# A change to a kernel

A Trainium2 kernel in Tile. Each change is traced through the code before it is run; then its result is given, and at the end why.

## The inputs

From the reference program:

~~~python
D_MODEL = 1024
BATCH = 1
SEQ = 256
DEPTH = 1
GRID_W = 64
CTX_LEN = 256
N_MIXERS = 2
N_CONV_LAYERS = (DEPTH + N_MIXERS - 1) // N_MIXERS
N_DELTA_LAYERS = DEPTH // N_MIXERS
CONV_WIDTH = 31
DN_HEADS = 8
DN_HEAD_DIM = D_MODEL // DN_HEADS
DN_SHORT_CONV = 5
DN_CHUNK = 64
N_DIRS = 2
DN_QKV = 3 * D_MODEL
DN_IN = 4 * D_MODEL + 2 * N_DIRS * DN_HEADS
FFN_HIDDEN = 4 * D_MODEL
EPS = 1e-6
DEPTH_2 = 2
BLOCK_Q = 128
MLA_HEADS = 6
MLA_Q_LORA = 384
MLA_KV_LORA = 256
MLA_NOPE = 64
MLA_ROPE = 32
MLA_V = 64
ROPE_THETA = 10000.0
DSA_HEADS = 5
DSA_DIM = 64
IDX_HEADS = 8
IDX_DIM = 64
DSA_TOPK = 256
SB_HEADS = 5
SB_DIM = 64
REL_BUCKETS = 32
REL_MAX_DIST = 128
D_FF = -(-8 * D_MODEL // (3 * 256)) * 256
PLE_DIM = 256
MIX_WIDTH = MLA_HEADS * MLA_V + DSA_HEADS * DSA_DIM + SB_HEADS * SB_DIM
D_IN = sum(IN_SPLITS)
_drawn_inputs = setup_inputs
def setup_inputs(seed=0):
    out = dict(first_inputs(seed))
    for name, value in second_inputs(seed + 1).items():
        if name != "x":
            out[name + "_2"] = value
    return out
def setup_inputs(seed=0):
    import zlib
    import numpy as np
    out = dict(_drawn_inputs(seed))
    spreads = {}
    factors = {'norm1_g': 5.307,
     'norm2_g': 3.363,
     'conv_b_pw1': 5.529,
     'conv_b_dw': 3.539,
     'conv_ln_g': 4.745,
     'conv_ln_b': 5.328,
     'conv_b_pw2': 4.036,
     'mla_q_norm_2': 7.229,
     'mla_kv_norm_2': 3.897,
     'ple_norm_2': 4.545}
    for name, (base, spread) in spreads.items():
        noise = np.random.default_rng([zlib.crc32(name.encode()), seed]).standard_normal(out[name].shape)
        drawn = base * np.exp(spread * noise) if base else spread * noise
        out[name] = __import__('jax').numpy.asarray(drawn.astype(out[name].dtype))
    for name, factor in factors.items():
        out[name] = (out[name] * factor).astype(out[name].dtype)
    return out
~~~

## The kernel

This version passes the check below. Parts that the changes do not touch are left out, as marked.

~~~python
import math
from contextlib import ExitStack
import numpy as np
import concourse.bass as bass
import concourse.tile as tile
from concourse import mybir
from concourse._compat import with_exitstack
F32 = mybir.dt.float32
F32R = mybir.dt.float32r
AF = mybir.ActivationFunctionType
ALU = mybir.AluOpType
AX = mybir.AxisListType
P = 128
T = 256
D = 1024
KB = D // P
TAPS = 31
SEG = 64
NSEG = T // SEG
PADW = SEG + TAPS - 1
NHID = 4096 // P
NFF = 2816 // P
# ... lines 23 to 29 stand in the diff
LAYERS = 2
CONV_DVE = [0, 2, 3, 5, 6]
CONV_POOL = [1, 4]
CONV_PE = [(7, TAPS), (6, 21)]
CONV_TAKEN = {k: n for k, n in CONV_PE if n < TAPS}
_QUARTERS = [(piece, c, kh) for piece in (4, 3, 2, 5) for c in range(2) for kh in range(2)]
PW1_MODS = {2 * n + 1: _QUARTERS[n] for n in range(8)}
CONV_MODS = _QUARTERS[8:14]
def _plan():
    plan = []
    def mod(piece, c, kh):
        plan.append((("mod", piece, c, kh), 2048, False))
    def mats(name, layer, n):
        for i in range(n):
            plan.append(((name, layer, i), 1024, True))
    for piece, c in ((1, 0), (0, 0), (1, 1), (0, 1)):
        for kh in range(2):
            mod(piece, c, kh)
    for i in range(16):
        plan.append((("pw1", 0, i), 1024, True))
        if i in PW1_MODS:
            mod(*PW1_MODS[i])
    for q in CONV_MODS + _QUARTERS[14:]:
        mod(*q)
    mats("pw2", 0, 8)
    for half in range(2):
        mats("w1", half, 16)
        mats("w2", half, 16)
# ... lines 58 to 69 stand in the diff
        mats("dn", l, 22)
        mats("pg", l, 8)
    return plan
def _groups(plan):
    groups, i = [], 0
    while i < len(plan):
        n = 1
        if plan[i][2] and i + 1 < len(plan) and plan[i + 1][2] and plan[i][1] + plan[i + 1][1] <= 2048:
            n = 2
        groups.append(list(range(i, i + n)))
        i += n
    return groups
PLAN = _plan()
GROUPS = _groups(PLAN)
_OFF = np.concatenate([[0], np.cumsum([384, 256, 32, 320, 64, 64, 512, 64, 8, 320, 320, 320])])
CQ, CKV, KR, DQ, DK, DV, IQ, IK, IW, SQ, SK, SV = [int(o) for o in _OFF[:-1]]
# ... lines 86 to 100 stand in the diff
def _uq_cols():
    cols = []
    for h in range(6):
        b = 96 * h
        cols += _r(b, 96) + _r(b + 80, 16) + _r(b + 64, 16)
    return cols
UQ_COLS = _uq_cols()
UK_COLS = [128 * h + i for h in range(6) for i in range(64)]
UV_COLS = [128 * h + 64 + i for h in range(6) for i in range(64)]
def _rows(w):
    k, m = w.shape
    return w.reshape(k // P, P, m).transpose(1, 0, 2)
def _tiled(w):
    k, m = w.shape
    return w.reshape(k // P, P, m // P, P).transpose(1, 2, 0, 3).reshape(P, -1)
# ... lines 116 to 121 left out
def _flat_stream(a):
    parts = {}
    def cut(name, l, arr, width):
        for i in range(arr.shape[1] // width):
            parts[(name, l, i)] = arr[:, i * width : (i + 1) * width]
# ... lines 127 to 132 left out
    pw1 = a["conv_w_pw1"][0].reshape(D, 2, KB, P)[:, ::-1].transpose(0, 2, 1, 3).reshape(D, 2 * D)
    cut("pw1", 0, _tiled(pw1), 1024)
    cut("pw2", 0, _mixed(a["conv_w_pw2"][0], PW2_EARLY, PW2_LATE), 1024)
    for half in range(2):
        w1 = a["mlp_w1"][0][:, half * 2048 : (half + 1) * 2048]
        if half == 0:
            w1 = np.concatenate([_mixed(w1[:, :D], ALL_K, []), _tiled(w1[:, D:])], axis=1)
        else:
            w1 = _tiled(w1)
        cut("w1", half, w1, 1024)
        cut("w2", half, _tiled(a["mlp_w2"][0][half * 2048 : (half + 1) * 2048]), 1024)
# ... lines 144 to 151 stand in the diff
        cut("ukv", l, both, 768)
        cut("pp", l, _tiled(a["w_ple_proj_2"][l]), 1024)
        cut("wo", l, _mixed(a["w_o_2"][l], WO_EARLY, WO_LATE), 1024)
        gu = np.stack([_tiled(a["w_gate_2"][l]).reshape(P, NFF, 1024), _tiled(a["w_up_2"][l]).reshape(P, NFF, 1024)], axis=2)
        cut("gu", l, gu.reshape(P, -1), 1024)
        cut("dn", l, _tiled(a["w_down_2"][l]), 1024)
        cut("pg", l, _tiled(a["w_ple_gate_2"][l]), 1024)
    out = []
    for g in GROUPS:
        blk = np.concatenate([parts[PLAN[i][0]] for i in g], axis=1)
        assert blk.shape == (P, sum(PLAN[i][1] for i in g))
        out.append(np.ascontiguousarray(blk).reshape(-1))
    return np.concatenate(out)
def _vec_layout():
    off, pos = {}, 0
    for name, n in (
        ("c", 8), ("b_mod", 48), ("norm1_g", 8), ("norm2_g", 8), ("final_g", 8), ("b_pw1", 16),
        ("b_dw", 8), ("ln_g", 8), ("ln_b", 8), ("b_pw2", 8), ("attn_norm", 16), ("ffn_norm", 16),
        ("ple_norm", 16), ("final_norm", 8), ("q_norm", 6), ("kv_norm", 4), ("rel", 5), ("w_dw", 8 * TAPS),
# ... lines 171 to 175 left out
def _vectors(a):
# ... lines 177 to 182 left out
    got = {
        "c": cols(a["c"]), "b_mod": cols(a["b_mod"]), "norm1_g": cols(a["norm1_g"]),
        "norm2_g": cols(a["norm2_g"]), "final_g": cols(a["final_g"]), "b_pw1": cols(a["conv_b_pw1"]),
# ... lines 186 to 188 left out
        "q_norm": cols(a["mla_q_norm_2"]), "kv_norm": cols(a["mla_kv_norm_2"]), "rel": rel, "w_dw": wdw,
# ... lines 190 to 192 left out
def _const_layout():
    off, pos = {}, 0
    for name, n in (
        ("ident", 128), ("ones", 128), ("ntri", 128), ("nones", 128), ("strict", 128), ("sneg", 128),
        ("cmask", 384), ("cs", 256), ("hot", 384),
# ... lines 198 to 202 left out
def _constants():
# ... lines 204 to 211 left out
    cmask = np.concatenate([diag, np.zeros((P, P)), diag], axis=1)
# ... lines 213 to 222 left out
    got = {
        "ident": ident, "ones": ones, "ntri": ntri, "nones": -ones, "strict": strict, "sneg": sneg,
        "cmask": cmask, "cs": cs, "hot": hot,
# ... lines 226 to 228 left out
class Weights:
    def __init__(self, nc, raw_pool, split_pool, stream, whole):
# ... lines 231 to 235 left out
        for g, idx in enumerate(GROUPS):
            self.goff.append(off)
# ... lines 238 to 242 left out
        self.raw = {}
# ... lines 244 to 247 left out
        self.at = 0
        self.paused = False
    def _raw(self, i):
        g, pos = self.group_of[i]
        if g not in self.raw:
            w = sum(PLAN[j][1] for j in GROUPS[g])
            if PLAN[i][2] or i < 8:
                t = self.raw_pool.tile([P, 2048], F32, tag="raw", name=f"raw{g}")
# ... lines 256 to 261 left out
    def load(self, upto):
        while self.next_load <= min(upto, len(PLAN) - 1):
            self.parts[self.next_load] = self._raw(self.next_load)
            self.next_load += 1
    def hi(self, upto):
        self.load(upto)
        while self.next_split <= min(upto, len(PLAN) - 1):
            i = self.next_split
            if PLAN[i][2]:
                raw = self.parts.pop(i)
                hi = self.split_pool.tile([P, 1024], F32R, tag="hi", name=f"hi{i}")
                self.nc.scalar.copy(hi[:, : PLAN[i][1]], raw)
                self.half[i] = (raw, hi)
            self.next_split += 1
    def rest(self, upto):
        for i in sorted(self.half):
            if i <= upto:
                raw, hi = self.half.pop(i)
                w = PLAN[i][1]
                lo = self.split_pool.tile([P, 1024], F32R, tag="lo", name=f"lo{i}")
                self.nc.vector.tensor_sub(lo[:, :w], raw, hi[:, :w])
                self.parts[i] = (hi, lo)
    def _look(self, i):
        n = LOOK
        while n and i + 1 < self.limit:
# ... lines 287 to 289 left out
    def ahead(self, hi=False):
        if self.paused:
            return
        if hi:
            self.hi(self._look(self.at - 1))
        self.rest(self._look(self.at - 1))
    def get(self, key):
        i = self.at
        assert PLAN[i][0] == key, (PLAN[i][0], key)
        if self.paused and PLAN[i][2]:
            assert i in self.parts
        elif PLAN[i][2]:
            self.hi(self._look(i))
            self.rest(i)
        else:
            self.load(i + (4 if PLAN[i - 1][0][0] == "mod" and i > 8 else LOOK))
        self.at += 1
        return self.parts.pop(i)
@with_exitstack
def tile_conformer_then_mixer(ctx: ExitStack, tc: tile.TileContext, stream, xT, pT, vec, con, out):
# ... lines 310 to 312 left out
    rawp = ctx.enter_context(tc.tile_pool(name="rawp", bufs=3))
    spp = ctx.enter_context(tc.tile_pool(name="spp", bufs=LOOK + 1))
    xsp = ctx.enter_context(tc.tile_pool(name="xsp", bufs=2))
    tp = ctx.enter_context(tc.tile_pool(name="tp", bufs=2))
    big = ctx.enter_context(tc.tile_pool(name="big", bufs=1))
    dram = ctx.enter_context(tc.tile_pool(name="dram", bufs=1, space=bass.MemoryType.DRAM))
    pp_ = ctx.enter_context(tc.tile_pool(name="pp_", bufs=8, space=bass.MemoryType.PSUM))
    def bank(name):
        return pp_.tile([P, 512], F32, tag="b", name=name)
# ... lines 322 to 328 left out
    def whole(g):
        n = len(wholes)
        wholes.append(g)
        if n % 5 >= 2 and n >= 8:
            return rawp.tile([P, 2048], F32, tag="raw", name=f"raw{g}")
        if (n + (n < 8)) % 2 == 0:
            return cp.tile([P, 2048], F32, tag="pp", name=f"raw{g}")
        return xsp.tile([P, 2048], F32, tag="cx", name=f"raw{g}", bufs=1)
    W = Weights(nc, rawp, spp, stream, whole)
    W.limit = [key for key, _, _ in PLAN].index(("pw2", 0, 0))
    def V(name, i=0, n=None):
        off, cnt = VEC[name]
        return vecs[:, off + i : off + i + (n if n is not None else cnt - i)]
    def C(name):
        off, cnt = CON[name]
        return cons[:, off : off + cnt]
    ident, ones = C("ident"), C("ones")
    epst = cp.tile([P, 1], F32, name="epst")
    nc.vector.memset(epst, EPS)
    bg = []
    def slot():
        for g in list(bg):
            try:
                next(g)
            except StopIteration:
                bg.remove(g)
    def drain():
        while bg:
            slot()
    def ln_exp():
        nc.scalar.preload_act_table_set("natural_log_exp_and_others")
    def rsqrt_(dst, src, scale):
        n = src.shape[0]
        nc.scalar.activation(dst, src, AF.Ln, bias=epst[:n], scale=scale)
        nc.scalar.activation(dst, dst, AF.Exp, scale=-0.5)
    def split(xs, k, src):
        nc.scalar.copy(xs[:, k, :T], src)
        nc.vector.tensor_sub(xs[:, k, T:], src, xs[:, k, :T])
    def split_scaled(xs, k, src, g):
        nc.scalar.activation(xs[:, k, :T], src, AF.Copy, scale=g)
        nc.vector.scalar_tensor_tensor(xs[:, k, T:], src, g, xs[:, k, :T], ALU.mult, ALU.subtract)
    def square_add(acc, src, first, scale=None, tag="sq"):
        if first:
            if scale is None:
                nc.scalar.activation(acc, src, AF.Square)
            else:
                nc.scalar.activation(acc, src, AF.Square, scale=scale)
            return
        s = tp.tile([P, T], F32, tag="sq", name="sq", bufs=2)
        if scale is None:
            nc.scalar.activation(s, src, AF.Square)
        else:
            nc.scalar.activation(s, src, AF.Square, scale=scale)
        nc.gpsimd.tensor_add(acc, acc, s)
    def col_sum(src):
        ps = bank("cs_ps")
        nc.tensor.matmul(ps[:, :T], ones, src, start=True, stop=True)
        return ps[:, :T]
    def sum_split(acc, last):
        ps = bank("cs_ps")
# ... lines 389 to 391 left out
    def tok_sum(src):
        ps = bank("ts_ps")
        for t in range(2):
            nc.tensor.matmul(ps[:, t : t + 1], src[:, t * P : (t + 1) * P], ones[:, 0:1], start=True, stop=True)
        return ps[:, :2]
    def mm3(ps, hi, lo, xs, k, first, last):
        nc.tensor.matmul(ps, hi, xs[:, k, :T], start=first, stop=False)
        nc.tensor.matmul(ps, lo, xs[:, k, :T], start=False, stop=False)
        nc.tensor.matmul(ps, hi, xs[:, k, T:], start=False, stop=last)
    def gemm(name, l, n_chunks, xs, nk, evac, m0=0, i0=0, per=1024, after=None):
        state = {"m": m0, "k": 0, "ps": None}
        due = []
        for i in range(n_chunks):
            hi, lo = W.get((name, l, i0 + i))
            done = []
            for b in range(per // P):
                if state["k"] == 0:
                    state["ps"] = bank("g_ps")[:, :T]
                k = state["k"]
                s = slice(b * P, (b + 1) * P)
                mm3(state["ps"], hi[:, s], lo[:, s], xs, k, k == 0, k == nk - 1)
                state["k"] += 1
                if state["k"] == nk:
                    done.append((state["m"], state["ps"]))
                    state["m"] += 1
                    state["k"] = 0
            for d in due:
                evac(*d)
            due = done
            if i == n_chunks - 1:
                for d in due:
                    evac(*d)
            W.ahead()
            slot()
            if after is not None:
                after(i)
    class Mixed:
        def __init__(self, name, l, xs, early, late, evac):
            self.name, self.l, self.xs, self.early, self.late, self.evac = name, l, xs, early, late, evac
# ... lines 431 to 434 left out
        def _mm(self, hi, lo, b, m, k, first, last):
            ps, s, xs = self.out(m), slice(b * P, (b + 1) * P), self.xs
            kw = dict(skip_group_check=True)
            nc.tensor.matmul(ps, hi[:, s], xs[:, k, :T], start=first and m < 4, stop=False, **kw)
            nc.tensor.matmul(ps, lo[:, s], xs[:, k, :T], start=False, stop=False, **kw)
            nc.tensor.matmul(ps, hi[:, s], xs[:, k, T:], start=False, stop=last, **kw)
        def step(self):
            if self.banks is None:
                self.banks = [bank("mx_ps") for _ in range(4)]
            hi, lo = W.get((self.name, self.l, self.i))
            k = self.early[self.i]
            last = self.i == len(self.early) - 1 and not self.late
            for m in range(8):
                self._mm(hi, lo, m, m, k, self.i == 0, last)
            W.ahead()
            self.i += 1
        def finish(self):
            nl, b = len(self.late), 0
            for m in range(8):
                for j, k in enumerate(self.late):
                    if b % 8 == 0:
                        hi, lo = W.get((self.name, self.l, self.i))
                        self.i += 1
                    self._mm(hi, lo, b % 8, m, k, False, j == nl - 1)
                    b += 1
                self.evac(m, self.out(m))
                if m < KB - 2:
                    W.ahead()
    cz = cp.tile([P, KB, 32], F32, name="cz")
    nc.vector.memset(cz, 0.0)
    nc.scalar.activation(cz[:, :, 0], V("c"), AF.Silu)
# ... lines 466 to 504 left out
    xs = xsp.tile([P, KB, 512], F32R, tag="xs", name="xs_h1")
    diag_b = xsp.tile([P, KB, 512], F32, tag="xs", name="diag_b").rearrange("p k (j c) -> p (k j) c", c=P)
# ... lines 507 to 580 left out
        while k in CONV_TAKEN and k not in part_of:
# ... lines 582 to 591 left out
    def convs_pool():
        for k in CONV_POOL:
            while k not in glu:
                yield
            even, odd = cb[:, k, :], tp.tile([P, T], F32, tag="odd", name="odd", bufs=1)
            sums, moved = (even, odd), shift[0] is not None
            for j in range(TAPS):
                src = upad[:, k, :, j : j + SEG]
                if j == 0:
                    nc.scalar.activation(seg(even), src, AF.Identity, bias=V("b_dw", k, 1), scale=tap(k, j))
                elif j == 1 and not moved:
                    nc.scalar.activation(seg(odd), src, AF.Copy, scale=tap(k, j))
                else:
                    t = tp.tile([P, T], F32, tag="t384", name="product", bufs=6)
                    nc.scalar.activation(seg(t), src, AF.Copy, scale=tap(k, j))
                    if j == 1:
                        nc.gpsimd.tensor_tensor(odd, t, shift[0], ALU.subtract)
                    else:
                        nc.gpsimd.tensor_tensor(sums[j % 2], sums[j % 2], t, ALU.add)
                if j % 3 == 2:
                    yield
            nc.gpsimd.tensor_tensor(even, even, odd, ALU.add)
            bg.append(ln_sums(k, None if moved else nc.gpsimd))
            yield
    def conv_pe(k, n):
        ps = bank("conv_ps")[:, :T]
        for j in range(n):
            nc.tensor.matmul(ps, diag(k, j), upad[:, k, :, j : j + SEG], start=(j == 0), stop=(j == n - 1))
            if j % 4 == 3:
                yield
        if n < TAPS:
            part_of[k] = ps
        else:
            yield
            yield
            nc.vector.scalar_tensor_tensor(cb[:, k, :], ps, V("b_dw", k, 1), shift[0], ALU.add, ALU.subtract)
            bg.append(ln_sums(k, None))
    stat = bank("ln_ps")
    def ln_sums(k, eng):
        if eng is not None:
            while shift[0] is None and k != CONV_DVE[0]:
                yield
            if shift[0] is None:
                yield
                ps = col_sum(cb[:, k, :])
                yield
                shift[0] = tp.tile([P, T], F32, tag="mu", name="shift", bufs=1)
                nc.scalar.activation(shift[0], ps, AF.Copy, scale=1.0 / P)
            yield
            eng.tensor_tensor(cb[:, k, :], cb[:, k, :], shift[0], ALU.subtract)
            yield
        s = tp.tile([P, T], F32, tag="sq", name="sq", bufs=2)
        nc.scalar.activation(s, cb[:, k, :], AF.Square)
        yield
# ... lines 646 to 650 left out
    def ev_pw1(m, ps):
        k, gate = m // 2, m % 2 == 0
        if gate:
            sg = tp.tile([P, T], F32, tag="t256", name="sg", bufs=6)
            nc.scalar.activation(sg, ps, AF.Sigmoid, bias=V("b_pw1", KB + k, 1))
            sgs[k] = sg
        else:
            nc.vector.scalar_tensor_tensor(
                upad[:, k, :, TAPS // 2 : TAPS // 2 + SEG], seg(ps), V("b_pw1", k, 1), seg(sgs[k]), ALU.add, ALU.mult
            )
            glu.add(k)
# ... lines 662 to 664 left out
    bg.append(convs_dve())
    bg.append(convs_pool())
    gemm("pw1", 0, 16, xs, KB, ev_pw1, after=after_pw1)
# ... lines 668 to 673 left out
    for k, n in CONV_PE:
        for _ in conv_pe(k, n):
            slot()
# ... lines 677 to 680 left out
    W.limit = len(PLAN)
    first = W.at + 2
    W.hi(first + 1)
    W.load(first + 3)
    nc.sync.dma_start(cons[:, 256:], con[:, 256:])
    drain()
    W.rest(first)
# ... lines 688 to 690 left out
    nc.vector.tensor_scalar(mu, stat[:, :T], 1.0 / D, None, ALU.mult)
    m2 = tp.tile([P, T], F32, tag="t256", name="m2", bufs=6)
    nc.scalar.activation(m2, stat[:, :T], AF.Square, scale=1.0 / D)
    nc.vector.scalar_tensor_tensor(m2, stat[:, T:], 1.0 / D, m2, ALU.mult, ALU.subtract)
    rstd = tp.tile([P, T], F32, tag="rbc", name="rstd")
    rsqrt_(rstd, m2, 1.0)
    W.rest(first + 1)
    mod_add(2, 0, 24)
    nc.vector.scalar_tensor_tensor(G2, mods[:, 4, :], 1.0, V("norm2_g"), ALU.add, ALU.mult)
    nc.vector.tensor_mul(gb, mods[:, 2, :], V("b_pw2"))
    for k in range(KB):
        nc.gpsimd.tensor_scalar(h[:, k, :], h[:, k, :], gb[:, k : k + 1], None, ALU.add)
    nc.scalar.preload_act_table_set("silu_and_others")
    xs = xsp.tile([P, KB, 512], F32R, tag="xs", name="xs_ln")
# ... lines 705 to 707 left out
    def ev_pw2(m, ps):
        nc.vector.scalar_tensor_tensor(h[:, m, :], ps, mods[:, 2, m : m + 1], h[:, m, :], ALU.mult, ALU.add)
# ... lines 710 to 714 left out
        if m < KB - 2:
            nc.scalar.activation(hg[:, m, :], h[:, m, :], AF.Copy, scale=G2[:, m : m + 1])
        else:
            nc.vector.tensor_scalar_mul(hg[:, m, :], h[:, m, :], G2[:, m : m + 1])
    pw2 = Mixed("pw2", 0, xs, PW2_EARLY, PW2_LATE, ev_pw2)
# ... lines 720 to 724 left out
    def ln_act(k):
        t = normed[k] = tp.tile([P, T], F32, tag="t256", name="lnx", bufs=6)
        nc.scalar.activation(t, cb[:, k, :], AF.Silu, scale=V("ln_g", k, 1), bias=V("ln_b", k, 1))
# ... lines 728 to 730 left out
    for k in range(KB + 2):
# ... lines 732 to 737 left out
        if 0 < k <= KB:
            split(xs, k - 1, normed[k - 1])
        if k == 1:
            W.hi(first + 2)
            W.rest(first + 2)
        if k > 1:
            slot()
        W.paused = True
        if k - 2 in PW2_EARLY:
            pw2.step()
        W.paused = False
        if k in (4, 6):
            W.hi(W.at + k // 2 - 2)
            W.rest(W.at + k // 2 - 2)
# ... lines 752 to 755 left out
    rsqrt_(rbc, sum_split(accA, sq_last[0]), 1.0 / D)
    xs = xsp.tile([P, KB, 512], F32R, tag="xs", name="xs_h2")
# ... lines 758 to 760 left out
    def bias_tiles():
        for hh in range(5):
            relb = tp.tile([32, P], F32, tag="relb", name="relb", bufs=1)
            nc.vector.tensor_copy(relb, V("rel", hh, 1)[:32].to_broadcast([32, P]))
            yield
            ps = bank("rel_ps")
            nc.tensor.matmul(ps[:, :384], relb, C("hot")[:32], start=True, stop=True)
            yield
            rs = tp.tile([P, 384], F32, tag="t384", name="relrow", bufs=6)
            nc.scalar.copy(rs, ps[:, :384])
            nc.gpsimd.dma_start(skew[hh, :P], rs)
            flat = skew[hh].rearrange("p c -> (p c)")
            for c0, base, n in ((0, 255, 128), (128, 127, 256)):
                src = flat[base : base + P * 383].rearrange("(p c) -> p c", c=383)[:, :n]
                nc.gpsimd.dma_start(biasr[:, hh, c0 : c0 + n], src)
            yield
    squares = {}
    def w1_square(m, ps):
        a = squares[m] = tp.tile([P, T], F32, tag="t256", name="actv", bufs=6)
# ... lines 780 to 786 left out
    xh2 = xs
    mod_add(5, 0, 8)
    w1a = Mixed("w1", 0, xh2, ALL_K, [], None)
    first = W.at
    W.rest(first + 1)
# ... lines 792 to 794 left out
    W.paused = True
    for k in range(KB + 1):
# ... lines 797 to 800 left out
        if k > 0:
            nc.vector.scalar_tensor_tensor(
                xh2[:, k - 1, T:], hg[:, k - 1, :], mods[:, 3, k - 1 : k], xh2[:, k - 1, :T], ALU.add, ALU.subtract
# ... lines 804 to 808 left out
        if k > 1:
            W.hi(first + k)
            W.rest(first + k)
    W.paused = False
    W.ahead(hi=True)
    order = [0, 4, 1, 5, 2, 6, 3, 7]
    w1_square(0, w1a.out(0))
    for i, m in enumerate(order):
# ... lines 817 to 819 left out
    gemm("w1", 0, 8, xh2, KB, ev_w1, m0=8, i0=8, after=lambda i: bg.append(bias_tiles()) if i == 2 else None)
    def ev_w2a(m, ps):
        nc.vector.scalar_tensor_tensor(h[:, m, :], ps, mods[:, 5, m : m + 1], h[:, m, :], ALU.mult, ALU.add)
    gemm("w2", 0, 16, act, 16, ev_w2a)
    bigt = big.tile([P, BIG], F32R, tag="big", name="big2")
    act = act_of["act"] = bigt[:, : 16 * 512].rearrange("p (k t) -> p k t", k=16)
    gemm("w1", 1, 16, xh2, KB, ev_w1)
# ... lines 827 to 829 left out
    nc.vector.tensor_mul(fa, V("final_g"), V("attn_norm", 0, KB))
    xs = xsp.tile([P, KB, 512], F32R, tag="xs", name="xs_l0")
    def ev_w2(m, ps):
        nc.vector.scalar_tensor_tensor(h[:, m, :], ps, mods[:, 5, m : m + 1], h[:, m, :], ALU.mult, ALU.add)
        split_scaled(xs, m, h[:, m, :], fa[:, m : m + 1])
        square_add(accA, h[:, m, :], m == 0)
        square_add(accB, h[:, m, :], m == 0, scale=V("final_g", m, 1))
    gemm("w2", 1, 16, act, 16, ev_w2)
    def layer(l, xs, accA, accB):
# ... lines 839 to 843 left out
        def carve(n):
            s = slice(pos[0], pos[0] + n)
# ... lines 846 to 850 left out
        proj = carve(14 * T).rearrange("p (m t) -> p m t", m=14)
        cx = xsp.tile([P, 5, 512], F32R, tag="cx", name="cx", bufs=1)
        qT = carve(6 * T).rearrange("p (m t) -> p m t", m=6)
        kT = carve(6 * T).rearrange("p (m t) -> p m t", m=6)
        mv = carve(2 * 384).rearrange("p (t c) -> p t c", t=2)
        bn = carve(5 * 384).rearrange("p (m t) -> p m t", m=5)
        isc = carve(384)
        wk = carve(384)
        mix = xsp.tile([P, KB, 512], F32R, tag="xs", name=f"mix{l}")
        rr = tp.tile([P, T], F32, tag="rbc", name="rr")
        rt = tp.tile([P, 2], F32, tag="rt", name="rt")
        r1 = None if accB is None else tp.tile([P, T], F32, tag="r1", name="r1", bufs=1)
        def token_scales():
            ln_exp()
            if accB is None:
                sums = col_sum(accA), tok_sum(accA)
                yield
                rsqrt_(rr, sums[0], 1.0 / D)
                rsqrt_(rt, sums[1], 1.0 / D)
# ... lines 870 to 872 left out
            for dst, one, fn in ((rr, r1, col_sum), (rt, r1t, tok_sum)):
                t = tp.tile(list(dst.shape), F32, tag="rtmp%d" % dst.shape[1], name="rtmp", bufs=1)
                todo.append((dst, one, t, fn(accA), fn(accB)))
            yield
            for dst, one, t, sA, sB in todo:
                rsqrt_(one, sA, 1.0 / D)
            yield
            for dst, one, t, sA, sB in todo:
                nc.vector.tensor_tensor(t, sB, one, ALU.mult)
                nc.vector.tensor_tensor(t, t, one, ALU.mult)
                rsqrt_(dst, t, 1.0 / D)
                nc.vector.tensor_tensor(dst, dst, one, ALU.mult)
        vps = []
        for t in range(2):
            vps.append(bank("v_ps"))
        for i in range(4):
            hi, lo = W.get(("v", l, i))
            for j in range(2):
                k = 2 * i + j
                s = slice(j * VW, (j + 1) * VW)
                for t in range(2):
                    xh = xs[:, k, t * P : (t + 1) * P]
                    xl = xs[:, k, T + t * P : T + (t + 1) * P]
                    nc.tensor.matmul(vps[t][:, :VW], xh, hi[:, s], start=(k == 0), stop=False)
                    nc.tensor.matmul(vps[t][:, :VW], xh, lo[:, s], start=False, stop=False)
                    nc.tensor.matmul(vps[t][:, :VW], xl, hi[:, s], start=False, stop=(k == KB - 1))
            W.ahead()
            if i == 0:
                bg.append(token_scales())
            slot()
        while bg:
            slot()
        for t in range(2):
            nc.scalar.activation(v[:, t, :], vps[t][:, :384], AF.Copy, scale=rt[:, t : t + 1])
            nc.vector.tensor_scalar(
                iw[:, t, :], vps[t][:, 384:VW], rt[:, t : t + 1], 8.0 ** -0.5, ALU.mult, ALU.mult
            )
# ... lines 910 to 919 stand in the diff
                split_scaled(cx, m, t, g)
                if m < 3:
# ... lines 922 to 964 stand in the diff
                nc.scalar.activation(rl, ps[:, :384], AF.Relu, scale=0.125)
                for t, s in ((0, slice(0, 128)), (1, slice(128, 384))):
                    w = iw[:, t, hh : hh + 1]
                    if hh == 0:
                        nc.vector.tensor_scalar_mul(isc[:, s], rl[:, s], w)
                    else:
                        nc.vector.scalar_tensor_tensor(isc[:, s], rl[:, s], w, isc[:, s], ALU.mult, ALU.add)
            yield
            cm = C("cmask")
            nc.vector.tensor_add(isc, isc, cm)
            m8 = tp.tile([P, 2, 8], F32, tag="m8", name="m8", bufs=1)
            for it in range(8):
                for t, s in ((0, slice(0, 128)), (1, slice(128, 384))):
# ... lines 978 to 991 stand in the diff
                o_ps[0] = bank("o_ps")[:, :T]
            o = o_ps[0]
            nc.tensor.matmul(o[b : b + 64, 0:256], vt(0), pT_[:, 0:256], start=True, stop=True)
            nc.tensor.matmul(o[b : b + 64, 128:256], vt(1), pT_[:, 256:384], start=False, stop=True, skip_group_check=True)
            if g % 2 == 1:
                split(mix, g // 2, o)
                mixed.add(g // 2)
        o_ps = [None]
        def soft_head(g, qh, kh, mask, scale, vt):
            ps = bank("s_ps")
            nc.tensor.matmul(ps[:, 0:128], qh[:, 0:128], kh[:, 0:128], start=True, stop=True)
# ... lines 1003 to 1005 left out
            for t, s in ((0, slice(0, 128)), (1, slice(128, 384))):
                nc.vector.tensor_tensor_reduce(
                    pr[:, s], ps[:, s], mask[:, s], 1.0, -3.0e38, ALU.add, ALU.max, mx[:, t : t + 1]
                )
            nc.vector.tensor_scalar_mul(mx[:, 2:4], mx[:, 0:2], -scale)
            for t, s in ((0, slice(0, 128)), (1, slice(128, 384))):
                nc.scalar.activation(
                    pr[:, s], pr[:, s], AF.Exp, bias=mx[:, 2 + t : 3 + t], scale=scale, accum_out=mx[:, 4 + t : 5 + t]
                )
            nc.vector.reciprocal(mx[:, 6:8], mx[:, 4:6])
# ... lines 1016 to 1021 stand in the diff
            pts = tp.tile([P, 384], F32, tag="t384", name="pts", bufs=6)
            nc.scalar.copy(pts, pt[:, :384])
            yield
            value_out(g, vt, pts)
        def stick_head(g, qh, kh, vt):
            ps = bank("z_ps")
            nc.tensor.matmul(ps[:, 0:256], kh[:, 0:128], qh, start=True, stop=True)
            nc.tensor.matmul(ps[:, 256:384], kh[:, 128:256], qh[:, 128:256], start=False, stop=True, skip_group_check=True)
            sp = tp.tile([P, 384], F32, tag="t384", name="sp", bufs=6)
            z = ps[:, :384]
            nc.scalar.activation(sp, z, AF.Abs)
            nc.scalar.activation(sp, sp, AF.Exp, scale=-1.0)
            nc.scalar.activation(sp, sp, AF.Ln, bias=1.0)
            nc.vector.scalar_tensor_tensor(sp, z, 0.0, sp, ALU.max, ALU.add)
            nc.vector.tensor_mul(sp[:, 0:128], sp[:, 0:128], C("strict"))
            nc.vector.tensor_mul(sp[:, 256:384], sp[:, 256:384], C("strict"))
            yield
            kw = dict(start=False, stop=True, skip_group_check=True)
            nc.tensor.matmul(ps[:, 0:256], C("ntri"), sp[:, 0:256], **kw)
            nc.tensor.matmul(ps[:, 128:256], C("nones"), sp[:, 256:384], **kw)
            nc.tensor.matmul(ps[:, 256:384], C("ntri"), sp[:, 256:384], **kw)
            w = tp.tile([P, 384], F32, tag="t384", name="sw", bufs=6)
            nc.vector.tensor_add(ps[:, 0:128], ps[:, 0:128], C("sneg"))
            nc.vector.tensor_add(ps[:, 256:384], ps[:, 256:384], C("sneg"))
            nc.scalar.activation(w, ps[:, :384], AF.Exp)
            yield
            value_out(g, vt, w)
        queue = []
        def heads():
            live = []
            while len(mixed) < KB:
                for g in list(live):
                    try:
                        next(g)
                    except StopIteration:
                        live.remove(g)
                if queue:
                    g = queue.pop(0)()
# ... lines 1060 to 1068 stand in the diff
                11 + hh, proj[b : b + 64, a, :], proj[b : b + 64, c, :], lambda kt: v[:, kt, 64 * hh : 64 * hh + 64]
# ... lines 1070 to 1076 stand in the diff
            a, b = dq_at[hh]
            return lambda: soft_head(
# ... lines 1079 to 1102 stand in the diff
            for k in range(2):
                s = slice((2 * j + k) * P, (2 * j + k + 1) * P)
                mm3(ps, hi[:, s], lo[:, s], cx[:, 3:5], k, k == 0, k == 1)
            nc.vector.tensor_mul(kT[0:64, 2 * j, :], ps[0:64], rk[0:64])
            nc.vector.tensor_mul(kT[0:64, 2 * j + 1, :], ps[64:128], rk[64:128])
        W.ahead()
        slot()
        hi, lo = W.get(("ukv", l, 1))
        for t in range(2):
            ps = bank("uv_ps")[:, :384]
            for k in range(2):
                s = slice(k * 384, (k + 1) * 384)
                xh = cx[:, 3 + k, t * P : (t + 1) * P]
                xl = cx[:, 3 + k, T + t * P : T + (t + 1) * P]
                nc.tensor.matmul(ps, xh, hi[:, s], start=(k == 0), stop=False)
                nc.tensor.matmul(ps, xh, lo[:, s], start=False, stop=False)
                nc.tensor.matmul(ps, xl, hi[:, s], start=False, stop=(k == 1))
# ... lines 1120 to 1142 stand in the diff
        def ev_o(m, ps):
            nc.vector.tensor_add(h[:, m, :], ps, h[:, m, :])
            split_scaled(xf, m, h[:, m, :], V("ffn_norm", KB * l + m, 1))
            square_add(accF, h[:, m, :], m == 0)
        wo = Mixed("wo", l, mix, WO_EARLY, WO_LATE, ev_o)
        for k in WO_EARLY:
            while k not in mixed:
                slot()
            wo.step()
            slot()
        drain()
# ... lines 1154 to 1157 left out
        rsqrt_(rf, col_sum(accF), 1.0 / D)
        sgf = {}
        def ev_gu(m, ps):
            k = m // 2
            if m % 2 == 0:
                sg = tp.tile([P, T], F32, tag="t256", name="sgf", bufs=6)
# ... lines 1164 to 1166 left out
            else:
                t = tp.tile([P, T], F32, tag="t256", name="upv", bufs=6)
# ... lines 1169 to 1171 left out
        gemm("gu", l, 44, xf, KB, ev_gu)
        accP = tp.tile([P, T], F32, tag="accA", name="accP")
        xg = xsp.tile([P, KB, 512], F32R, tag="xs", name=f"xg{l}")
        def ev_dn(m, ps):
            nc.vector.tensor_add(h[:, m, :], ps, h[:, m, :])
            split_scaled(xg, m, h[:, m, :], V("ple_norm", KB * l + m, 1))
            square_add(accP, h[:, m, :], m == 0)
        gemm("dn", l, 22, act, NFF, ev_dn)
        ln_exp()
        rp = tp.tile([P, T], F32, tag="rbc", name="rp")
        rsqrt_(rp, col_sum(accP), 1.0 / D)
        accN = tp.tile([P, T], F32, tag="accB", name="accN")
        xnext = None if last else xsp.tile([P, KB, 512], F32R, tag="xs", name=f"xn{l}")
        def ev_pg(m, ps):
            t = tp.tile([P, T], F32, tag="t256", name="plg", bufs=6)
# ... lines 1187 to 1190 left out
            if not last:
                split_scaled(xnext, m, h[:, m, :], V("attn_norm", KB * (l + 1) + m, 1))
            square_add(accN, h[:, m, :], m == 0)
        gemm("pg", l, 8, xg, KB, ev_pg)
        return xnext, accN, None
    state = (xs, accA, accB)
# ... lines 1197 to 1200 left out
    rsqrt_(rn, col_sum(state[1]), 1.0 / D)
    for k in range(KB):
        nc.vector.scalar_tensor_tensor(h[:, k, :], h[:, k, :], V("final_norm", k, 1), rn, ALU.mult, ALU.mult)
# ... lines 1204 to 1224 left out
~~~

## The check

Each version is built for the chip and then run in the instruction-level simulator with its race detector on. The run must end, and the outputs must be finite and agree with the reference within bounds. A version can fail by a data race, a semaphore race, a deadlock, NaN or inf, wrong values, a read of memory that it has not written, or a refusal by the build. The simulator fills memory that was never written with NaN and refuses most reads of bytes that still belong to an earlier tile. Tile gives a tile its slot at its first write; tiles of one tag take their slots in the order in which the code first writes them, while other ready work may be reordered; a deadlock over slots is found when the kernel is built.

## Change 1, to the kernel above

~~~diff
--- before.py
+++ after.py
@@ -23,7 +23,7 @@
 BIG = NFF * 512
 ALL_K = list(range(KB))
 PW2_EARLY, PW2_LATE = [0, 1, 2, 3], [4, 5, 6, 7]
-WO_EARLY, WO_LATE = [0, 1, 2, 6, 7], [3, 4, 5]
+WO_EARLY, WO_LATE = [6, 7, 3, 4, 5], [0, 1, 2]
 EPS = 1e-6
 NEG = -1.0e30
 VW = 392
@@ -58,12 +58,10 @@
     for l in range(LAYERS):
         for i in range(4):
             plan.append((("v", l, i), 2 * VW, True))
-        mats("in", l, 11)
-        for i in range(3):
-            plan.append((("uq", l, i), 768, True))
-        plan.append((("ukv", l, 0), 768, True))
-        plan.append((("ukv", l, 1), 768, True))
-        mats("in2", l, 8)
+        mats("in", l, 19)
+        for name, n in (("ukv", 2), ("uq", 3)):
+            for i in range(n):
+                plan.append(((name, l, i), 768, True))
         mats("pp", l, 2)
         mats("wo", l, 8)
         mats("gu", l, 44)
@@ -86,15 +84,15 @@
 def _r(start, n):
     return list(range(start, start + n))
 def _in_tiles():
-    t = [_r(CQ + 128 * j, 128) for j in range(3)]
+    t = [_r(IK, 64) * 2]
+    t += [_r(IQ + 128 * j, 128) for j in range(4)]
+    t += [_r(SQ, 128), _r(SK, 128), _r(SQ + 128, 128), _r(SK + 128, 128)]
+    t.append(_r(KR, 32) + _r(KR + 16, 16) + _r(KR, 16) + _r(SK + 256, 64))
+    t.append(_r(DQ + 256, 64) + _r(SQ + 256, 64))
+    t.append(_r(DK, 64) * 2)
+    t += [_r(DQ, 128), _r(DQ + 128, 128)]
     t += [_r(CKV + 128 * j, 128) for j in range(2)]
-    t.append(_r(KR, 32) + _r(KR + 16, 16) + _r(KR, 16) + _r(SK + 256, 64))
-    t += [_r(IQ + 128 * j, 128) for j in range(4)]
-    t.append(_r(IK, 64) * 2)
-    t += [_r(SQ, 128), _r(SK, 128), _r(SQ + 128, 128), _r(SK + 128, 128)]
-    t.append(_r(DK, 64) * 2)
-    t.append(_r(DQ + 256, 64) + _r(SQ + 256, 64))
-    t += [_r(DQ, 128), _r(DQ + 128, 128)]
+    t += [_r(CQ + 128 * j, 128) for j in range(3)]
     return t
 IN_TILES = _in_tiles()
 V_COLS = _r(SV, 320) + _r(DV, 64) + _r(IW, 8)
@@ -144,8 +142,7 @@
     for l in range(LAYERS):
         win = a["w_in_2"][l]
         cut("v", l, _rows(win[:, V_COLS]).reshape(P, -1), 2 * VW)
-        cut("in", l, _tiled(win[:, sum(IN_TILES[:11], [])]), 1024)
-        cut("in2", l, _tiled(win[:, sum(IN_TILES[11:], [])]), 1024)
+        cut("in", l, _tiled(win[:, sum(IN_TILES, [])]), 1024)
         cut("uq", l, _tiled(a["mla_w_uq_2"][l][:, UQ_COLS]), 768)
         ukv = a["mla_w_ukv_2"][l]
         both = np.concatenate([_tiled(ukv[:, UK_COLS]), _rows(ukv[:, UV_COLS]).reshape(P, -1)], axis=1)
@@ -910,10 +907,21 @@
         cacc = tp.tile([P, T], F32, tag="cacc", name="cacc", bufs=1)
         kacc = tp.tile([P, T], F32, tag="kacc", name="kacc", bufs=1)
         CS = C("cs")
-        ready, mixed = set(), set()
-        slots = {5: 5, 6: 0, 7: 1, 8: 2, 9: 3, 10: 4, 11: 7, 12: 8, 13: 9, 14: 10, 15: 11, 16: 6, 17: 12, 18: 13}
+        mixed = set()
+        have = set()
+        def rope_keys(d):
+            t1 = tp.tile([P, T], F32, tag="rope1", name="rope1", bufs=1)
+            t2 = tp.tile([P, T], F32, tag="rope2", name="rope2", bufs=1)
+            nc.vector.tensor_mul(t1[0:32], d[0:32], CS[0:32])
+            nc.vector.tensor_mul(t2[0:32], d[32:64], CS[32:64])
+            for b in (64, 96):
+                nc.vector.tensor_add(kT[b : b + 32, 0, :], t1[0:32], t2[0:32])
+            yield
+            nc.scalar.copy(kT[64:128, 1:6, :], kT[64:128, 0:1, :].to_broadcast([64, 5, T]))
         def ev_in(m, ps):
-            if m < 5:
+            have.add(m)
+            if m >= 14:
+                m = m - 16 if m >= 16 else m - 11
                 t = tp.tile([P, T], F32, tag="t256", name="cfull", bufs=6)
                 nc.vector.tensor_mul(t, ps, rr)
                 g = V("q_norm", 3 * l + m, 1) if m < 3 else V("kv_norm", 2 * l + m - 3, 1)
@@ -922,43 +930,47 @@
                     square_add(cacc, t, m == 0)
                 else:
                     square_add(kacc, t, m == 3)
-                if m == 4:
-                    bg.append(c_norms())
+                if m in (2, 4):
+                    bg.append(q_norm() if m == 2 else kv_norm())
                 return
-            d = proj[:, slots[m], :]
-            if m in (11, 13, 16, 17, 18):
+            d = proj[:, m, :]
+            if m in (5, 7, 10, 12, 13):
                 nc.vector.scalar_tensor_tensor(d, ps, 0.125, rr, ALU.mult, ALU.mult)
             else:
                 nc.vector.tensor_mul(d, ps, rr)
-            if m == 5:
-                t1 = tp.tile([P, T], F32, tag="rope1", name="rope1", bufs=1)
-                t2 = tp.tile([P, T], F32, tag="rope2", name="rope2", bufs=1)
-                nc.vector.tensor_mul(t1[0:32], d[0:32], CS[0:32])
-                nc.vector.tensor_mul(t2[0:32], d[32:64], CS[32:64])
-                for hh in range(6):
-                    nc.gpsimd.tensor_tensor(kT[64:96, hh, :], t1[0:32], t2[0:32], ALU.add)
+            if m == 9:
+                bg.append(rope_keys(d))
+            if m == 6:
+                queue.append(sb_head(1))
+            if m == 8:
+                queue.extend(sb_head(hh) for hh in (2, 3))
             if m == 10:
-                bg.append(indexer())
-            if m == 14:
-                queue.extend(sb_head(hh) for hh in (1, 2, 3))
-            if m == 16:
                 queue.append(sb_head(4))
         rq = tp.tile([P, T], F32, tag="rq", name="rq", bufs=1)
         rk = tp.tile([P, T], F32, tag="rk", name="rk", bufs=1)
         rkt = tp.tile([P, 2], F32, tag="rkt", name="rkt", bufs=1)
-        def c_norms():
-            rsqrt_(rq, col_sum(cacc), 1.0 / 384)
-            rsqrt_(rk, col_sum(kacc), 1.0 / 256)
-            rsqrt_(rkt, tok_sum(kacc), 1.0 / 256)
-            yield
+        def kv_norm():
+            yield
+            sums = col_sum(kacc), tok_sum(kacc)
+            yield
+            rsqrt_(rk, sums[0], 1.0 / 256)
+            rsqrt_(rkt, sums[1], 1.0 / 256)
+        def q_norm():
+            yield
+            sums = col_sum(cacc)
+            yield
+            rsqrt_(rq, sums, 1.0 / 384)
+            nc.vector.tensor_mul(rq[64:128], rq[64:128], CS[64:128])
         def indexer():
             for hh in range(8):
                 if hh % 2 == 0:
                     yield
+                while 1 + hh // 2 not in have:
+                    yield
                 b = 64 * (hh % 2)
                 ps = bank("ix_ps")
-                q = proj[b : b + 64, hh // 2, :]
-                kk = proj[b : b + 64, 4, :]
+                q = proj[b : b + 64, 1 + hh // 2, :]
+                kk = proj[b : b + 64, 0, :]
                 nc.tensor.matmul(ps[:, 0:128], q[:, 0:128], kk[:, 0:128], start=True, stop=True)
                 nc.tensor.matmul(ps[:, 128:384], q[:, 128:256], kk, start=True, stop=True)
                 rl = tp.tile([P, 384], F32, tag="t384", name="rl", bufs=6)
@@ -978,14 +990,16 @@
                     src = isc if it == 0 else wk
                     nc.vector.max(m8[:, t, :], src[:, s])
                     nc.vector.match_replace(wk[:, s], m8[:, t, :], src[:, s], -3.0e38)
-                if it % 2 == 1:
-                    yield
+                yield
             nc.vector.tensor_tensor(wk, wk, isc, ALU.is_equal)
             nc.vector.scalar_tensor_tensor(wk, wk, NEG, cm, ALU.mult, ALU.add)
             for hh in range(5):
                 nc.gpsimd.tensor_tensor(bn[:, hh, :], biasr[:, hh, :], wk, ALU.add)
-            ready.add("bn")
-            yield
+            yield
+            while 13 not in have:
+                yield
+            queue.extend(dsa_head(hh) for hh in range(5))
+            queue.append(sb_head(0))
         def value_out(g, vt, pT_):
             b = 64 * (g % 2)
             if g % 2 == 0:
@@ -1016,6 +1030,7 @@
             for t, s in ((0, slice(0, 128)), (1, slice(128, 384))):
                 nc.vector.tensor_scalar_mul(pr[:, s], pr[:, s], mx[:, 6 + t : 7 + t])
             yield
+            yield
             pt = bank("pt_ps")
             for j in range(3):
                 nc.tensor.transpose(pt[:, j * P : (j + 1) * P], pr[:, j * P : (j + 1) * P], ident)
@@ -1060,9 +1075,9 @@
                     next(g)
                     live.append(g)
                 yield
-        sq_at = {0: (7, 0), 1: (7, 64), 2: (9, 0), 3: (9, 64), 4: (6, 64)}
-        sk_at = {0: (8, 0), 1: (8, 64), 2: (10, 0), 3: (10, 64), 4: (5, 64)}
-        dq_at = {0: (12, 0), 1: (12, 64), 2: (13, 0), 3: (13, 64), 4: (6, 0)}
+        sq_at = {0: (5, 0), 1: (5, 64), 2: (7, 0), 3: (7, 64), 4: (10, 64)}
+        sk_at = {0: (6, 0), 1: (6, 64), 2: (8, 0), 3: (8, 64), 4: (9, 64)}
+        dq_at = {0: (12, 0), 1: (12, 64), 2: (13, 0), 3: (13, 64), 4: (10, 0)}
         def sb_head(hh):
             (a, b), (c, _) = sq_at[hh], sk_at[hh]
             return lambda: stick_head(
@@ -1070,7 +1085,7 @@
             )
         def mla_head(hh):
             return lambda: soft_head(
-                hh, qT[0:96, hh, :], kT[0:96, hh, :], C("cmask"), 96.0 ** -0.5,
+                hh, qT[:, hh, :], kT[:, hh, :], C("cmask"), 96.0 ** -0.5,
                 lambda kt: mv[:, kt, 64 * hh : 64 * hh + 64],
             )
         def dsa_head(hh):
@@ -1079,24 +1094,16 @@
                 6 + hh, proj[b : b + 64, a, :], proj[b : b + 64, 11, :], bn[:, hh, :], 1.0,
                 lambda kt: v[:, kt, 320:384],
             )
-        gemm("in", l, 11, xs, KB, ev_in)
-        for i in range(3):
-            hi, lo = W.get(("uq", l, i))
-            for j in range(2):
-                hh = 2 * i + j
-                ps = bank("uq_ps")[:, :T]
-                for k in range(3):
-                    s = slice((3 * j + k) * P, (3 * j + k + 1) * P)
-                    mm3(ps, hi[:, s], lo[:, s], cx, k, k == 0, k == 2)
-                nc.vector.tensor_mul(qT[0:64, hh, :], ps[0:64], rq[0:64])
-                t1 = tp.tile([P, T], F32, tag="t256", name="qr1", bufs=6)
-                t2 = tp.tile([P, T], F32, tag="t256", name="qr2", bufs=6)
-                nc.vector.tensor_mul(t1[64:96], ps[64:96], CS[64:96])
-                nc.vector.tensor_mul(t2[64:96], ps[96:128], CS[96:128])
-                nc.gpsimd.tensor_tensor(t1[64:96], t1[64:96], t2[64:96], ALU.add)
-                nc.gpsimd.tensor_tensor(qT[64:96, hh, :], t1[64:96], rq[64:96], ALU.mult)
-            W.ahead()
-            slot()
+        def residual():
+            for k in range(KB):
+                nc.vector.scalar_tensor_tensor(h[:, k, :], h[:, k, :], V("final_g", k, 1), r1, ALU.mult, ALU.mult)
+                if k % 2:
+                    yield
+        if r1 is not None:
+            bg.append(residual())
+        bg.append(indexer())
+        bg.append(heads())
+        gemm("in", l, 19, xs, KB, ev_in)
         hi, lo = W.get(("ukv", l, 0))
         for j in range(3):
             ps = bank("uk_ps")[:, :T]
@@ -1120,23 +1127,30 @@
             nc.scalar.activation(mv[:, t, :], ps, AF.Copy, scale=rkt[:, t : t + 1])
         W.ahead()
         slot()
-        queue.extend(mla_head(hh) for hh in range(6))
-        bg.append(heads())
-        gemm("in2", l, 8, xs, KB, ev_in, m0=11)
-        while "bn" not in ready:
-            slot()
-        queue.extend(dsa_head(hh) for hh in range(5))
-        queue.append(sb_head(0))
+        due = []
+        for i in range(4):
+            done = []
+            if i < 3:
+                hi, lo = W.get(("uq", l, i))
+                for j in range(2):
+                    ps = bank("uq_ps")[:, :T]
+                    for k in range(3):
+                        s = slice((3 * j + k) * P, (3 * j + k + 1) * P)
+                        mm3(ps, hi[:, s], lo[:, s], cx, k, k == 0, k == 2)
+                    done.append((2 * i + j, ps))
+            for hh, ps in due:
+                nc.vector.tensor_mul(qT[:, hh, :], ps, rq)
+                queue.append(mla_head(hh))
+            due = done
+            if i < 3:
+                W.ahead()
+                slot()
         px = xsp.tile([P, 5, 512], F32R, tag="cx", name="px", bufs=1)
         for k in range(2):
             split(px, k, pTs[:, k, :])
         pp = cp.tile([P, KB, T], F32, tag="pp", name="pp")
         def ev_pp(m, ps):
             nc.scalar.copy(pp[:, m, :], ps)
-        if r1 is not None:
-            for k in range(KB):
-                nc.gpsimd.tensor_tensor(h[:, k, :], h[:, k, :], r1, ALU.mult)
-                nc.gpsimd.tensor_scalar(h[:, k, :], h[:, k, :], V("final_g", k, 1), None, ALU.mult)
         gemm("pp", l, 2, px, 2, ev_pp)
         accF = tp.tile([P, T], F32, tag="accA", name="accF")
         xf = xsp.tile([P, KB, 512], F32R, tag="xs", name=f"xf{l}")
~~~

### Trace

1. The hunks, in order.
- `WO_EARLY, WO_LATE` become `[6,7,3,4,5]`, `[0,1,2]`; feed `_mixed` and `Mixed`.
- `_plan`: 19 "in" chunks, then 2 "ukv", 3 "uq".
- `_in_tiles` reordered; `_flat_stream` cuts one "in".
- New `have`, `rope_keys` (tags rope1, rope2; VectorE writes `kT[64:96]`, `kT[96:128]`; ScalarE broadcast copy); `ev_in` renumbered.
- `c_norms` split into `kv_norm`, `q_norm` (`rq[64:128]` times `CS[64:128]`).
- `indexer` starts before the gemm, queues dsa heads and `sb_head(0)`.
- One extra `yield` in `soft_head`; new `*_at` tables; `mla_head` contracts 128 rows.
- `residual` on VectorE; uq loop after ukv with delayed evacuation, tag "b"; GpSimd residual removed.

2. Do tile numbers agree? New tiles: 0 IK, 1-4 IQ, 5 SQ, 6 SK, 7 SQ+128, 8 SK+128, 9 KR|SK+256, 10 DQ+256|SQ+256, 11 DK, 12-13 DQ, 14-15 CKV, 16-18 CQ: 19 in all. The remap gives 14→3, 15→4, 16→0, 18→2, so `m == 3` starts `kacc` and `m == 0` starts `cacc`. The 0.125 set (5,7,10,12,13) is the query tiles. `sq_at`, `sk_at`, `dq_at` and `proj[..., 11, :]` match this list. `proj` has 14 slots, 0..13. Consistent.

3. Do the indexer and stick heads read `proj` before it is written? `have.add(m)` and the write sit in one `ev_in` call with no yield, and head hh waits on `while 1 + hh // 2 not in have`. Tile 0 is evacuated before tile 1. `sb_head(1)` needs 5, 6 and is queued at m=6; heads 2, 3 need 7, 8, queued at m=8; head 4 needs 9, 10, queued at m=10. The dsa heads wait on `while 13 not in have` and come after the `bn` writes. Each read follows its write in trace order.

4. Are the new `rope_keys` operands legal? `nc.vector.tensor_add(kT[b:b+32,0,:], t1[0:32], t2[0:32])` has both inputs at partition 0, same quadrant. The Trainium skill, "VectorE: DVE Perf Modes", limits the refusal to SBUF inputs with different start partitions; the output start is not compared. `d[32:64]` pairs with `CS[32:64]`, `rq[64:128]` with `CS[64:128]`. The ScalarE copy spans partitions 64..127 on both sides, `[64,5,T]`, slot 0 into slots 1..5, no overlap. `carve` is left out, so the dtype view of `kT` cannot be read. The copy is traced in the slot after chunk 11, long before any mla head.

5. Is the rotary algebra preserved? Old query rows 64:96 were `(ps[64:96]*CS[64:96] + ps[96:128]*CS[96:128]) * rq`. New rows 64:96 and 96:128 hold the two terms times `rq` separately, and `kT` holds the same rotated key in both bands. The 128-row contraction sums them to the old score; scale `96.0 ** -0.5` is unchanged. Equal.

6. Is `rk` traced before its read? In `gemm`, chunk i's evac runs at iteration i+1, and the last chunk's in its own iteration. m=15 evacuates at i=16; slot 16 runs the first `yield`, slot 17 the sums, slot 18 both `rsqrt_`. The ukv loop reads `rk` and `rkt` after that. Closed by the slot at i=18.

7. Is `rq` traced before its read? m=18 evacuates at i=18 and appends `q_norm`; slot 18 passes its first yield. The `slot()` after uk runs `col_sum(cacc)`; the `slot()` after uv runs `rsqrt_(rq, ...)` and the `CS` multiply. The first `tensor_mul(qT[:, hh, :], ps, rq)` is at uq i=1. `cx[:, 0:3]` is complete at i=18. In order.

8. Do head pairs reach `value_out` in the right order? An even g allocates the shared `o_ps[0]`, an odd g writes rows 64:128 of it and splits. One head starts per slot. A stick head reaches `value_out` 2 slots after its start, a soft head now 3. Sticks g=12,13,14,15 are queued in order. The tail is dsa g=6..10, then `sb_head(0)` g=11. Start g=10 at slot s: output at s+3. g=11 starts at s+1: output at s+3. Within that slot `for g in list(live)` visits g=10 first, since it was appended first, so g=10 allocates before g=11 writes. This holds if `soft_head` has three yields in all; lines 1003-1005 are left out.

9. Do the groups interleave in the queue? Count indexer slots, slot n following chunk n: yield at 0; hh 0,1 at slot 2 (tile 1 arrives at i=2); hh 2,3 at 3; 4,5 at 4; 6,7 at 5; `it` 0..7 at slots 6..13; `bn` at 14; `queue.extend` at 15, with 13 in `have` since i=14. Sticks start at 7, 9, 10, 11 and finish by 13. dsa start at slots 15..19 (19 is the uk slot), g=11 at 20, both finishing at 22 (uq i=1). Slot 21 starts nothing. mla 0 and 1 are queued at i=1; head 0 starts at 22 and reaches `value_out` at 25, after g=11. No pair is split.

10. Can eight "b" banks deadlock? At uq i=1: two `due` banks, two new uq banks, `o_ps` of pair (8,9) closed at 21, g=10's score bank read at its start, g=11's `z_ps` read at 21. The `due` banks are read before the slot. At slot 22: two uq banks, `pt_ps`, `o_ps`, `s_ps`: five. During the gemm, up to slot 14: two `g_ps`, an index bank, two stick banks, one `o_ps`. In `wo.step` four `mx_ps` are held: slots 24, 25 are pp, the five early steps find k=6,7,3,4,5 already mixed and run slots 26..30 while mla 4, 5 start (26, 27). Beside the four: one `o_ps` held across a slot, plus `s_ps` and `pt_ps`, read within their own slot. At most seven; each is released by reads already traced.

11. Can t384 (`bufs=6`) run out? A soft head holds `pr` from its start to the transpose three slots later, so three are live. The oldest head then takes `pts` after its transposes are traced, yields, and `value_out` follows.

12. Step 11 shows a further printed `yield` after the `pts` copy, so steps 8-10 need correcting: a soft head has three printed yields (two, then one after `pts`). Start s runs to yield 1, s+1 yield 2, s+2 transposes and yield 3, s+3 `value_out`. The figure s+3 stands. Live t384: two `pr`, one fresh `pr`, two `pts`: five of six. During slots 2..5 `rl` is transient and no head is live. Fits.

13. Residual: `(h*final_g)*r1` equals the removed pair; `r1` is written by `token_scales`, drained by `while bg`. The in1 and in0 both start at partition 0. `h` is next used in `ev_o`. The removed `while "bn" not in ready` wait is replaced by queueing after the `bn` writes. `px` takes tag cx (`bufs=1`) after the last uq matmul reading `cx` is traced. `wo` still has 5 steps plus 24/8=3 late chunks, 8 in all; late k=0,1,2 run after `drain()`.

14. Weighing. No printed line gives a certain fault. The riskiest new access is g=11 writing `o_ps[0]` in the same slot that g=10 allocates it, closed by `for g in list(live)` with `live.append(g)` order. Next are the output-shifted VectorE write into `kT[96:128]` and slot pressure on tags "b" and t384, both within the counts above. A pass is expected, with a build refusal or slot deadlock as residual risks.

Verdict before the run: it passes the check (chance of passing: 66 in 100).

### Result

The version passed the check.

## Why change 1 passed

A near version deadlocked:

~~~text
DeadlockException: Deadlock detected!
Tile o_ps_5026 (needed by I-5027, InstMatmult from kernel.py::1001) is waiting for a slot of tag 'b' of pool 'pp_' (bufs=8); all of that tag's slots are held by cs_ps_4999, cs_ps_5004, ts_ps_5001, uk_ps_4953, uk_ps_4960, uk_ps_4967, uv_ps_5010, uv_ps_5017.
Tile raw84_5317 (needed by I-5318, InstDMACopy from kernel.py::256) is waiting for a slot of tag 'raw' of pool 'rawp' (bufs=3); all of that tag's slots are held by raw81_5006, raw82_5101, raw83_5196.
If the tiles on a line above must be live at the same time, raise bufs= for their tag or give some of them another tag.
  line 1232, in kernel: with tile.TileContext(nc) as tc:
~~~

From that version to this one (the hunks that bear on the fault; one other is left out):

~~~diff
--- before.py
+++ after.py
@@ -92,6 +92,6 @@
     t.append(_r(DK, 64) * 2)
     t += [_r(DQ, 128), _r(DQ + 128, 128)]
+    t += [_r(CKV + 128 * j, 128) for j in range(2)]
     t += [_r(CQ + 128 * j, 128) for j in range(3)]
-    t += [_r(CKV + 128 * j, 128) for j in range(2)]
     return t
 IN_TILES = _in_tiles()
@@ -922,5 +922,5 @@
             have.add(m)
             if m >= 14:
-                m -= 14
+                m = m - 16 if m >= 16 else m - 11
                 t = tp.tile([P, T], F32, tag="t256", name="cfull", bufs=6)
                 nc.vector.tensor_mul(t, ps, rr)
@@ -931,4 +931,6 @@
                 else:
                     square_add(kacc, t, m == 3)
+                if m in (2, 4):
+                    bg.append(q_norm() if m == 2 else kv_norm())
                 return
             d = proj[:, m, :]
@@ -948,10 +950,15 @@
         rk = tp.tile([P, T], F32, tag="rk", name="rk", bufs=1)
         rkt = tp.tile([P, 2], F32, tag="rkt", name="rkt", bufs=1)
-        def c_norms():
-            sums = col_sum(kacc), tok_sum(kacc), col_sum(cacc)
+        def kv_norm():
+            yield
+            sums = col_sum(kacc), tok_sum(kacc)
             yield
             rsqrt_(rk, sums[0], 1.0 / 256)
             rsqrt_(rkt, sums[1], 1.0 / 256)
-            rsqrt_(rq, sums[2], 1.0 / 384)
+        def q_norm():
+            yield
+            sums = col_sum(cacc)
+            yield
+            rsqrt_(rq, sums, 1.0 / 384)
             nc.vector.tensor_mul(rq[64:128], rq[64:128], CS[64:128])
         def indexer():
@@ -1098,5 +1105,4 @@
         bg.append(heads())
         gemm("in", l, 19, xs, KB, ev_in)
-        bg.append(c_norms())
         hi, lo = W.get(("ukv", l, 0))
         for j in range(3):
@@ -1105,5 +1111,6 @@
                 s = slice((2 * j + k) * P, (2 * j + k + 1) * P)
                 mm3(ps, hi[:, s], lo[:, s], cx[:, 3:5], k, k == 0, k == 1)
-            uk.append(ps)
+            nc.vector.tensor_mul(kT[0:64, 2 * j, :], ps[0:64], rk[0:64])
+            nc.vector.tensor_mul(kT[0:64, 2 * j + 1, :], ps[64:128], rk[64:128])
         W.ahead()
         slot()
@@ -1118,12 +1125,7 @@
                 nc.tensor.matmul(ps, xh, lo[:, s], start=False, stop=False)
                 nc.tensor.matmul(ps, xl, hi[:, s], start=False, stop=(k == 1))
-            uv.append(ps)
+            nc.scalar.activation(mv[:, t, :], ps, AF.Copy, scale=rkt[:, t : t + 1])
         W.ahead()
         slot()
-        for j, ps in enumerate(uk):
-            nc.vector.tensor_mul(kT[0:64, 2 * j, :], ps[0:64], rk[0:64])
-            nc.vector.tensor_mul(kT[0:64, 2 * j + 1, :], ps[64:128], rk[64:128])
-        for t, ps in enumerate(uv):
-            nc.scalar.activation(mv[:, t, :], ps, AF.Copy, scale=rkt[:, t : t + 1])
         due = []
         for i in range(4):
~~~

The place where the two versions part is tag "b" of `pp_` (`bufs=8`) around the ukv chunks. The rule comes from the message: a ninth tile of the tag waits for a release, and the build stops if none can come.

In the near version `bg.append(c_norms())` came after the gemm, and `uk.append(ps)` and `uv.append(ps)` put off the reads that need `rk` and `rkt`. Three `uk_ps`, two `cs_ps`, one `ts_ps` and two `uv_ps` make eight, the holders named. `heads()` stands before `c_norms` in `bg`, so `o_ps_5026` was requested before any reader of those banks was traced. Why the scheduler did not pull the `rsqrt_` reads forward is not shown. The `raw84_5317` line is likely downstream. No program was built.

Here CKV comes before CQ, and `bg.append(q_norm() if m == 2 else kv_norm())` starts `kv_norm` at i=16, so `rk` and `rkt` are traced in the slot of i=18. Each bank is then read directly after its matmuls: `nc.vector.tensor_mul(kT[0:64, 2 * j, :], ps[0:64], rk[0:64])` with its twin for rows 64:128, and `nc.scalar.activation(mv[:, t, :], ps, AF.Copy, ...)`. By hand count (not run), when g=8 asks for `o_ps` in the slot after uv, the only bank with no reader traced yet is the `cs_ps` of `q_norm`. The simulator pass settles nothing about the chip.

The trace in hindsight. The forecast was right. Step 6 carried it: `rk` is traced before the ukv loop. Step 10 never counted banks at the uk and uv slots, where the near version stopped, and omitted the `cs_ps` and `ts_ps` of the norms.

Step 10, "At slot 22: ... five", is false: no head transposes at 22 (g=10 did at 21), so `pt_ps` drops out and four remain. Its closing claim, "each is released by reads already traced", is also false: an `o_ps` held across a slot is read only by the `split(mix, g // 2, o)` of the odd head, traced in a later slot, and the four `mx_ps` are read only in `finish`. Step 11, "three slots later", is false: two slots; step 12 corrected it.

Steps 8, 9 and 12 rested on left-out lines of `soft_head`, step 4 on `carve`. The result settles the build refusal, slot deadlock and pair order doubts for the simulator.

To carry over. When a change moves a norm that PSUM evacuations depend on, count the live banks of the shared tag at every `slot()` between those matmuls and their first traced reader, including banks that background generators take there.
